# A change to a kernel

A Trainium2 kernel in raw Bass. Each change is traced through the code before it is run; then its result is given, and at the end why.

## The inputs

From the reference program:

~~~python
D_MODEL = 1024
BATCH = 1
SEQ = 1024
DEPTH = 1
MIX_WIDTH = D_MODEL
ATTN_WIDTH = MIX_WIDTH // 2
POOL_WIDTH = MIX_WIDTH - ATTN_WIDTH
HEAD_DIM = 64
N_HEADS = ATTN_WIDTH // HEAD_DIM
POOL_WINDOWS = (2, 4, 8, 16)
N_POOL_GROUPS = len(POOL_WINDOWS)
POOL_GROUP = POOL_WIDTH // N_POOL_GROUPS
D_FF = 4 * D_MODEL
PLE_DIM = 256
Q_BLOCK = 128
LN_EPS = 1e-5
RMS_EPS = 1e-6
DN_ALPHA = float((2 * DEPTH) ** 0.25)
DN_BETA = float((8 * DEPTH) ** -0.25)
PROJ_WIDTH = 3 * ATTN_WIDTH + POOL_WIDTH
_first_inputs = first_inputs
_narrow_inputs = first_inputs
CHUNK = 64
MIX_WIDTH_2 = D_MODEL
CONV_CH = MIX_WIDTH_2 // 2
CONV_WIDTH = 31
CONV_GROUPS = 8
HGRN_WIDTH = MIX_WIDTH_2 - CONV_CH
HGRN_HEADS = 4
HGRN_DK = HGRN_WIDTH // HGRN_HEADS
HGRN_DV = HGRN_WIDTH // HGRN_HEADS
IN_COLS = 2 * CONV_CH + 4 * HGRN_WIDTH
D_FF_2 = 4 * D_MODEL
GN_EPS = 1e-5
_first_inputs_2 = second_inputs
_narrow_inputs_2 = second_inputs
N_MEM = 256
EPS = 1e-6
MLSTM_HEADS = 4
QKV_BLOCK = 4
def setup_inputs(seed=0):
    out = dict(first_inputs(seed))
    for name, value in second_inputs(seed + 1).items():
        if name != "x":
            out[name + "_2"] = value
    for name, value in third_inputs(seed + 2).items():
        if name != "x":
            out[name + "_3"] = value
    return out
def setup_inputs(seed=0):
    import zlib
    import numpy as np
    out = dict(_drawn_inputs(seed))
    spreads = {}
    factors = {'g_norm_3': 2.792, 'conv_b_3': 10.27, 'g_head_3': 5.899, 'g_mem_3': 2.978}
    for name, (base, spread) in spreads.items():
        noise = np.random.default_rng([zlib.crc32(name.encode()), seed]).standard_normal(out[name].shape)
        drawn = base * np.exp(spread * noise) if base else spread * noise
        out[name] = __import__('jax').numpy.asarray(drawn.astype(out[name].dtype))
    for name, factor in factors.items():
        out[name] = (out[name] * factor).astype(out[name].dtype)
    return out
~~~

## The kernel

This version passes the check below. Parts that the changes do not touch are left out, as marked.

~~~python
import numpy as np
import concourse.bass as bass
import concourse.mybir as mybir
F32 = mybir.dt.float32
F32R = mybir.dt.float32r
ALU = mybir.AluOpType
ACT = mybir.ActivationFunctionType
AX = mybir.AxisListType
P = 128
S = 1024
D = 1024
NT = S // P
NK = D // P
HALF = 512
COLS = 512
NBANK = 4
# ... lines 17 to 23 left out
LN_EPS = 1e-5
# ... lines 25 to 28 left out
class Link:
    def __init__(self, sem):
        self.sem, self.n = sem, 0
# ... lines 32 to 35 left out
class Weights:
    def __init__(self, nc, sem):
        self.loaded = [sem("weights_loaded_0"), sem("weights_loaded_1")]
        self.mm_done = sem("mm_done")
        self.bank_free = sem("bank_free")
        self.issued = 0
        self.used = 0
        self.outs = 0
        self.ends = []
# ... lines 45 to 55 left out
def chunk(w, c, rows=0):
    return w[rows:rows + D, c * COLS:(c + 1) * COLS].rearrange("(k p) n -> p k n", p=P)
def pe_chunk(pe, m, lhs, rhs, n_out, wait_before=None):
    wt = m.wt
# ... lines 60 to 62 left out
    for g in range(n_out):
        G = wt.outs
# ... lines 65 to 74 left out
def pe_feature_chunk(pe, m, xT, width=S, **kw):
# ... lines 76 to 79 left out
def pe_token_chunk(pe, m, xT, tiles=NT, **kw):
# ... lines 81 to 83 left out
def low_part(m, dve, hi, x):
    return dve.tensor_tensor(m.parts(x), x, m.parts(hi).bitcast(F32), ALU.subtract)
def split_products(m, pe, out, lhs, rhs, first, last):
    pe.matmul(out, m.parts(lhs[0]), m.parts(rhs[0]), start=first, stop=False)
    pe.matmul(out, m.parts(lhs[0]), m.parts(rhs[1]), start=False, stop=False)
    return pe.matmul(out, m.parts(lhs[1]), m.parts(rhs[0]), start=False, stop=last)
# ... lines 90 to 95 left out
def split_first(dve, m, x, x_high, n, w_high):
    split_operand(dve, m, x[:, :, 0:HALF], x_high[:, :, 0:HALF])
    split_weights(dve, m, n, w_high)
    split_operand(dve, m, x[:, :, HALF:S], x_high[:, :, HALF:S])
def high_of(x_high, k, lo, hi):
    return x_high(k, lo, hi) if callable(x_high) else x_high[:, k, lo:hi]
def pe_split_chunk(pe, m, x, x_high, w_high, at, feature, first=False, wait_before=None, halves_first=False):
    wt = m.wt
    slot = m.wbuf[:, wt.used % 2]
    for g in range(8):
        pe.wait_ge(m.split_done, at - 1 if first and g == 0 else at)
        G = wt.outs
# ... lines 108 to 122 left out
    wt.used += 1
def quarter(t, h):
    return t[:, 4 * h:4 * h + 4, :].rearrange("p a (b n) -> p (a b) n", n=COLS)
def ln_stats(dve, m, i, src, link):
    link(dve, dve.bn_stats(m.stats[:, i % 2, 0, :], src[:, 0:HALF]))
    link(dve, dve.bn_stats(m.stats[:, i % 2, 1, :], src[:, HALF:D]))
    return dve.bn_aggr(m.mv[:, i % 2, :], m.stats[:, i % 2])
# ... lines 130 to 137 stand in the diff
        m.dve_link.n += 1
        dve.bn_stats(st[:, 0, :], x[:, 0:HALF]).then_inc(m.dve_link.sem, 1)
        m.dve_link(dve, dve.bn_stats(st[:, 1, :], x[:, HALF:D]))
        dve.bn_aggr(mv[:, 0:2], st.rearrange("p a b -> p (a b)")).then_inc(self.var_ready, 1)
    def rows(self, dve, i):
        m, x = self.m, self.m.X[:, i, :]
        mv = m.mv[:, i % 2]
        dve.wait_ge(self.root_ready, i + 1)
        m.dve_link(dve, dve.reciprocal(mv[:, 3:4], mv[:, 2:3]))
        dve.tensor_scalar(x, x, mv[:, 0:1], mv[:, 3:4], ALU.subtract, ALU.mult).then_inc(self.rows_ready, 1)
    def tile(self, i):
# ... lines 149 to 156 stand in the diff
            self.rows(dve, i - 1)
        if i >= self.LOW_LAG:
            self.low(dve, i - self.LOW_LAG)
        if i == NT - 1:
# ... lines 161 to 166 stand in the diff
            dve.wait_ge(m.gb_in, self.gb_at)
        m.dve_link(dve, dve.scalar_tensor_tensor(x, x, ALPHA, m.gb[:, 0, :], op0=ALU.mult, op1=ALU.mult))
        m.dve_link(dve, dve.scalar_tensor_tensor(x, m.gb[:, 1, :], ALPHA, x, op0=ALU.mult, op1=ALU.add))
    def tensor(self, pe, i):
        m = self.m
        pe.wait_ge(self.rows_ready, i + 1)
        for g in range(2):
            if i >= 1:
                pe.wait_ge(self.copied, 2 * i + g - 1)
# ... lines 176 to 178 left out
            t.then_inc(self.turned, 1)
    LAG = 3
    def tensor_before(self, g):
        if g >= self.LAG:
            self.tensor(self.m.pe, g - self.LAG)
# ... lines 184 to 189 stand in the diff
        act.wait_ge(self.var_ready, i + 1)
        act.activation(mv[:, 2:3], mv[:, 1:2], ACT.Sqrt, bias=m.eps_col(self.eps)).then_inc(self.root_ready, 1)
    def scalar_copy(self, act, i):
        m = self.m
        for k in range(NK):
            if k % 4 == 0:
                act.wait_ge(self.turned, 2 * i + k // 4 + 1)
            ins = act.activation(m.xT[:, k, i * P:(i + 1) * P], m.bank[:, 6 + k // 4, (k % 4) * P:(k % 4 + 1) * P],
                                 ACT.Identity, scale=self.gain[:, k:k + 1], bias=self.offset[:, k:k + 1])
            if k % 4 == 3:
                ins.then_inc(self.copied, 1)
        act.wait_ge(self.copied, 2 * i + 2)
        act.activation(m.parts(self.hi(i)), self.tile(i), ACT.Copy).then_inc(self.high, 1)
# ... lines 203 to 222 left out
def split_piece(dve, m, n, hi, j):
    if j == 0:
        dve.wait_ge(m.wt.loaded[n % 2], 16 * (n // 2 + 1))
    x, h = m.wbuf[:, n % 2, 2 * j:2 * j + 2, :], hi[:, 2 * j:2 * j + 2, :]
    m.dve_link(dve, high_part(m, dve, h, x))
    return low_part(m, dve, h, x)
def add_product(dve, m, i, n, base):
    x = m.X[:, i, n * COLS:(n + 1) * COLS]
# ... lines 231 to 237 stand in the diff
                lambda i: halves[:, i // 4, :, (i % 4) * P:(i % 4 + 1) * P])
# ... lines 239 to 244 stand in the diff
    with nc.Block() as block:
        @block.sync
        def _(sp):
# ... lines 248 to 250 left out
            norm.gb_at = m.gb_count
# ... lines 252 to 254 left out
        def _(pe):
            def products(c, before=None):
                slot = m.wbuf[:, (n0 + c) % 2]
                for g in range(NT):
                    G = wt.outs
# ... lines 260 to 275 left out
        def _(dve):
# ... lines 277 to 280 left out
            def add(i, n):
                G = base + NT * n + i
                c = slice(n * COLS, (n + 1) * COLS)
                old = m.R[4][:, 4 + i, c] if i < 4 else m.X[:, i, c]
                dve.wait_ge(wt.mm_done, G + 1)
                dve.scalar_tensor_tensor(m.X[:, i, c], old, ALPHA, m.bank[:, G % NBANK, :], op0=ALU.mult,
# ... lines 287 to 289 left out
            for i in range(NT):
                add(i, 1)
# ... lines 292 to 305 stand in the diff
    UP, DOWN = 8, 16
    OUTS = UP + DOWN
# ... lines 308 to 316 stand in the diff
        self.split_count = 0
    def place(self, n0, base):
        m = self.m
        self.n0, self.base = n0, base
        assert base % NBANK == 0
        self.slot = [(n0 + c) % 2 for c in range(2)]
        self.loaded0 = [16 * ((n0 + c) // 2) for c in range(2)]
        self.w_low = [m.wbuf[:, self.slot[c]] for c in range(2)]
        m.wt.plan([self.UP, self.DOWN] * self.PARTS)
# ... lines 326 to 342 left out
    def square(self, act, j, g):
        m = self.m
        act.wait_ge(m.wt.bank_free, NBANK + self.base + self.OUTS * j + g + 1)
        act.activation(self.h_place(self.h_low, g), self.relu_of, ACT.Square).then_inc(self.squared, 1)
# ... lines 347 to 357 left out
    def split_w(self, dve, c, j, n=None):
        dve.wait_ge(self.m.wt.loaded[self.slot[c]], self.loaded0[c] + 16 * (j + 1))
        self.split(dve, self.w_low[c], self.w_high[c], n, self.w_split)
    def lead_tensor(self, pe, n):
        tail = self.early
        if n == 0:
            pe.wait_ge(tail.x_low, 4)
            pe.wait_ge(tail.w_low_done, 4)
        self.up(pe, 0, n)
    def lead_vector(self, dve, n):
        if n == 0:
            dve.sem_inc(self.high_ready, 3)
# ... lines 370 to 376 stand in the diff
            self.split_h(dve, 0, n - 1)
# ... lines 378 to 393 stand in the diff
    if ada is not None:
        ada_in, ada_done, ada_out = m.sem("ada_in"), m.sem("ada_done"), m.sem("ada_out")
        ada_step = m.sem("ada_step")
        ada_k = ada.rearrange("(h k p) (j n) -> j h p k n", p=P, h=2, n=ADA)
# ... lines 398 to 400 left out
    with nc.Block() as block:
        @block.sync
        def _(sp):
# ... lines 404 to 434 left out
            else:
                sp.wait_ge(F.squared, 2 + UP * parts)
            tail.sync(sp)
            wt.load(sp, m.wbuf, following[0])
            if x_spill is not None:
# ... lines 440 to 442 left out
            wt.load(sp, m.wbuf, following[1])
        @block.tensor
        def _(pe):
# ... lines 446 to 456 stand in the diff
                    i, n = g // 2, g % 2
                    if before and n == 0:
                        before(i)
                    if g % 8 == 0:
                        pe.wait_ge(F.h_ready, UP * j + 4 * (g // 8) + 4)
                    pe.wait_ge(wt.bank_free, base + OUTS * j + UP + g + 1)
                    for k in range(COLS // P):
                        mm = split_products(m, pe, m.bank[:, g % NBANK, :],
                                            [h[:, k, i * P:(i + 1) * P] for h in (F.h_high, F.h_low)],
# ... lines 466 to 474 stand in the diff
            wt.outs += OUTS * parts
            tail.tensor(pe)
        @block.vector
        def _(dve):
            def down(j, g, first=False):
                i, n = g // 2, g % 2
                x = acc[:, i, n * COLS:(n + 1) * COLS]
                dve.wait_ge(wt.mm_done, base + OUTS * j + UP + g + 1)
                if first:
# ... lines 484 to 495 stand in the diff
                        F.split_w(dve, 1, j, h0 + 2)
                F.split_h(dve, j, UP - 1, h0 + UP)
# ... lines 498 to 512 stand in the diff
                        ahead(g // 2)
# ... lines 514 to 526 stand in the diff
            up_part(j)
            tail.vector_before(dve)
            for i in range(NT):
                down(j, 2 * i)
                down(j, 2 * i + 1)
                if x_spill is not None:
                    dve.wait_ge(x_back[i], 16)
                dve.wait_ge(wt.bank_free, NBANK + base + OUTS * j + UP + 2 * i + 2)
                tail.vector(dve, i)
# ... lines 536 to 547 stand in the diff
                F.square(act, parts - 1, g)
            tail.scalar(act)
        if ada is not None:
            @block.gpsimd
            def _(pool):
                def part(j):
# ... lines 554 to 572 left out
class NormTail:
    splits_x = False
    def __init__(self, m, norm, g, b):
        self.m, self.norm, self.g, self.b = m, norm, g, b
        m.norm_2 = norm
    def sync(self, sp):
        load_gb(sp, self.m, self.g, self.b)
        self.norm.gb_at = self.m.gb_count
    def vector_before(self, dve):
        pass
    def vector(self, dve, i):
# ... lines 584 to 620 stand in the diff
    mod_rows = m.mod_rows
    n_col = ADA // P
    with nc.Block() as block:
        @block.sync
        def _(sp):
            def spill(i):
                sp.wait_ge(tail.x_ready, i + 1)
                sp.dma_start(a.x_spill[i], m.X[:, i, :]).then_inc(m.spilled, 16)
            sp.dma_start(p_rows, a.p[0, 0].rearrange("(i p) n -> p i n", p=P)).then_inc(p_in, 16)
            sp.dma_start(w_ple, a.w_ple[0].rearrange("(k p) n -> p k n", p=P)).then_inc(p_in, 16)
# ... lines 631 to 642 left out
        def _(pe):
            def turn_p():
                pe.wait_ge(p_in, 32)
                for k in range(2):
                    for half in range(2):
                        n = 2 * k + half
                        if n >= 2:
                            pe.wait_ge(copied, n - 1)
                        for i in range(4):
                            t = pe.transpose(m.bank[:, 6 + n % 2, i * P:(i + 1) * P],
                                             p_rows[:, 4 * half + i, k * P:(k + 1) * P], m.ident)
                        t.then_inc(turned, 1)
            def ple(q):
                c, g = ORDER[q]
                if q >= 2:
                    pe.wait_ge(ple_free, q - 1)
                for k in range(2):
                    mm = pe.matmul(m.bank[:, 4 + q % 2, :], p_T[:, k, g * P:(g + 1) * P],
                                   w_ple[:, k, c * COLS:(c + 1) * COLS], start=(k == 0), stop=(k == 1))
                mm.then_inc(ple_done, 1)
            def modulation(n):
                j0, j1 = mod_sets[n]
                pe.wait_ge(parts_in, 16 * n + 16)
                for j in range(j0, j1):
                    for i in range(n_col):
# ... lines 668 to 699 stand in the diff
                tail.turn(pe, 4 + n)
                V.lead_tensor(pe, n)
        @block.vector
        def _(dve):
            def take(q):
                c, i = ORDER[q]
                x = m.X[:, i, c * COLS:(c + 1) * COLS]
                dve.wait_ge(gate_ready, q + 1)
                dve.wait_ge(ple_done, q + 1)
                dve.tensor_tensor(gate[q % 4], gate[q % 4], m.bank[:, 4 + q % 2, :], ALU.mult).then_inc(ple_free, 1)
                dve.wait_ge(ple_free, q + 1)
                m.dve_link(dve, dve.tensor_tensor(x, x, gate[q % 4], ALU.add))
                dve.sem_inc(gated, 1)
            def modulation(n):
                c0, c1 = n_col * mod_sets[n][0], n_col * mod_sets[n][1]
                dve.wait_ge(mod_done, n + 1)
                m.dve_link(dve, dve.tensor_tensor(m.mod[:, c0:c1], m.bank[:, 7, c0:c1], m.cols("b_ada", c0, c1 - c0), ALU.add))
                at, g = ((8, "g_pre_mix"), (32, "g_pre_ffn"))[n]
                part = m.mod[:, at:at + 8]
                m.dve_link(dve, dve.scalar_tensor_tensor(part, part, 1.0, m.cols(g, 0, 8), op0=ALU.add, op1=ALU.mult))
            residual = m.norm_2.residual
# ... lines 721 to 729 left out
            def norm(i):
# ... lines 731 to 757 left out
            norm(7)
# ... lines 759 to 762 left out
        @block.scalar
        def _(act):
            for n in range(4):
# ... lines 766 to 794 stand in the diff
                if n < 2:
                    tail.scalar_copy(act, NT - 2 + n)
                V.lead_scalar(act, n)
class Tail:
    LAG = 3
    splits_x = False
    def __init__(self, m, name, kind, gain, offset, gate=None, at=1):
        self.m, self.kind, self.gain, self.offset, self.gate, self.name = m, kind, gain, offset, gate, name
        self.stat_ready, self.root_ready, self.x_ready, self.x_root, self.rows_ready, self.turned, self.copied = (
            m.sem(f"{name}_{s}") for s in ("stat_ready", "root_ready", "x_ready", "x_root", "rows_ready", "turned", "copied"))
        self.xh, self.junk = [m.R[4][:, at + b, :] for b in range(2)], [m.R[4][:, at + 2 + b, :] for b in range(2)]
# ... lines 806 to 811 left out
        self.splits_x, self.lead, self.w_n, self.hi, self.w_high = True, lead, n, hi, w_high
        self.x_high, self.x_low, self.w_high_done, self.w_low_done = (
            m.sem(f"{self.name}_{s}") for s in ("x_high", "x_low", "w_high", "w_low"))
    def tile(self, i):
        return self.m.xT[:, :, i * P:(i + 1) * P]
# ... lines 817 to 837 left out
    def to_low(self, dve, i):
        dve.wait_ge(self.x_high, i + 1)
        low_part(self.m, dve, self.hi(i), self.tile(i)).then_inc(self.x_low, 1)
# ... lines 841 to 867 left out
    def norm(self, dve, i, gain, offset):
# ... lines 869 to 920 left out
    def scalar_copy(self, act, i):
        m = self.m
        for k in range(NK):
            if k % 4 == 0:
                act.wait_ge(self.turned, 2 * i + k // 4 + 1)
            ins = act.activation(m.xT[:, k, i * P:(i + 1) * P], m.bank[:, 6 + k // 4, (k % 4) * P:(k % 4 + 1) * P],
                                 ACT.Identity, scale=self.gain[:, k:k + 1],
                                 bias=self.offset[:, k:k + 1] if self.offset is not None else 0.0)
            if k % 4 == 3:
                ins.then_inc(self.copied, 1)
    def scalar(self, act, between=None):
        for i in range(NT + 2):
            if i < NT:
                self.scalar_first(act, i)
                if between:
                    between(i)
            if i >= 2:
                self.scalar_copy(act, i - 2)
            if i < NT:
                act.wait_ge(self.x_ready, i + 1)
                self.mean_square(act, self.m.X[:, i, :], i, self.m.xroot[:, i % 2], self.x_root)
            elif self.splits_x:
                self.lead.lead_scalar(act, i - NT)
        if self.splits_x:
            self.lead.lead_scalar(act, 2)
# ... lines 946 to 948 left out
class FirstProjection:
    def __init__(self, m):
        self.m, self.early = m, None
    def place(self, n0, base, w_high):
        self.n0, self.base, self.w_high = n0, base, w_high
    def product(self, pe, n):
        m, half, tile = self.m, n // 4, n % 4
        pe.wait_ge(m.wt.bank_free, self.base + n + 1)
        for k in range(NK):
            w = [t[:, k, tile * P:(tile + 1) * P] for t in (self.w_high, m.wbuf[:, self.n0 % 2])]
            v = [t[:, k, half * HALF:(half + 1) * HALF] for t in (self.x_high, m.xT)]
            mm = split_products(m, pe, m.bank[:, (self.base + n) % NBANK, :], w, v, k == 0, k == NK - 1)
        mm.then_inc(m.wt.mm_done, 1)
    def lead_tensor(self, pe, n):
        if n == 0:
            pe.wait_ge(self.early.x_low, 4)
            pe.wait_ge(self.early.w_low_done, 4)
        self.product(pe, n)
class FirstValues(FirstProjection):
# ... lines 968 to 972 left out
    def lead_scalar(self, act, n):
        self.take(act, n)
def project_2(nc, m, a, V, following):
    wt = m.wt
    wt.plan([8] * 6)
    base = wt.outs
    val, gate = m.R[2][:, 0:4, :], m.R[2][:, 4:8, :]
    q, fl, iv, g = m.R[3][:, 0:4, :], m.R[3][:, 4:8, :], m.i2, m.R[4][:, 4:8, :]
    irow = m.gb[:, 0, 0:HALF]
    irow_in, gated, tap = m.sem("b_i_in"), m.sem("conv_input"), m.sem("conv_tap")
    spare = m.extra[:].rearrange("p (k n) -> p k n", n=COLS)
    x_high, w_high = m.X, [None, quarter(m.R[4], 1), spare, quarter(m.R[4], 0), quarter(m.R[4], 1), spare]
    n0, split0 = wt.used, m.splits
    assert base == V.base and n0 == V.n0
    LEAD, TAKEN = 4, 3
# ... lines 988 to 1056 left out
def group_norm_and_hgrn(nc, m, a):
    wt = m.wt
    y, cv, hg = m.R[2][:, 4:8, :], m.R[2][:, 0:4, :], m.R[2][:, 4:8, :]
    q, sig, g = m.R[3][:, 0:4, :], m.R[3][:, 4:8, :], m.R[4][:, 4:8, :]
    W, X = m.R[1], m.X
    ex = m.extra[:].rearrange("p (b s) -> p b s", s=S)
    QS, E = [ex[:, b, :] for b in (0, 1)], [ex[:, b, :] for b in (2, 3)]
# ... lines 1064 to 1421 left out
def mix_out_2(nc, m, a, following, F):
    wt = m.wt
    tail = Tail(m, "post_mix", "gated rms", m.mod[:, 32:40], m.mod[:, 24:32], gate=m.gb[:, 0, :], at=0)
# ... lines 1425 to 1431 stand in the diff
        @block.sync
        def _(sp):
            wt.load(sp, m.wbuf, following[0])
            for i in range(NT):
                sp.wait_ge(tail.x_ready, i + 1)
                sp.dma_start(a.x_spill[i], m.X[:, i, :]).then_inc(m.mix_out[i // 4], 16)
            wt.load(sp, m.wbuf, following[1])
        @block.tensor
        def _(pe):
            pe_split_chunk(pe, m, m.R[2], x_high, w_high[0], split0 + 3, False,
                           wait_before=lambda g: pe.wait_ge(m.split_done, split0 + 4) if g == 4 else None)
            pe_split_chunk(pe, m, m.R[2], x_high, w_high[1], split0 + 5, False, wait_before=tail.tensor_before)
            tail.tensor(pe)
        @block.vector
        def _(dve):
# ... lines 1447 to 1452 left out
            for n in range(2):
                for i in range(NT):
                    G = base + 8 * n + i
# ... lines 1456 to 1471 left out
class FirstQueries(FirstProjection):
# ... lines 1473 to 1480 left out
    def lead_scalar(self, act, n):
        if n == 0:
            act.wait_ge(self.m.half_out[0], 16 * (NT + 4))
        self.take(act, n)
    def lead_vector(self, dve, n):
        pass
def project_attention(nc, m, a, Q, following):
    wt = m.wt
    wt.plan([8] * 4)
    base = wt.outs
# ... lines 1491 to 1495 left out
    tables_in, swapped, turned = m.sem("rope_tables_in"), m.sem("rope_swapped"), m.sem("rope_turned")
    spare = m.extra[:].rearrange("p (k n) -> p k n", n=COLS)
    w_high = [None, quarter(m.R[3], 0), quarter(m.R[3], 1), quarter(m.R[4], 0)]
    n0, split0 = wt.used, m.splits
    LEAD, TAKEN = 4, 3
    with nc.Block() as block:
# ... lines 1502 to 1510 left out
        part = lambda u: Q.dest(m, u)
# ... lines 1512 to 1566 left out
def dilated_attention(nc, m, a, chunks, following):
    wt = m.wt
# ... lines 1569 to 1574 left out
    F = Names()
    F.n0, F.base, F.split0 = wt.used, wt.outs, m.splits
# ... lines 1577 to 1582 left out
    F.feature = [f for _, f in chunks]
# ... lines 1584 to 1586 left out
    F.high = [[spare[:, j, :] for j in range(NK)], rest]
# ... lines 1588 to 1591 left out
    tab, s_done, max_ready, exp_ready, scaled, turned, copied, o_done, y_ready = (
        m.sem(f"da_{x}") for x in ("table_in", "scores", "max", "exp", "scaled", "turned", "copied", "out_done", "out"))
    F.w_high_ready, F.w_split, staged, m.stage_out = (
        m.sem("da_w_high_ready"), m.sem("da_w_split"), m.sem("da_staged"), [m.sem(f"da_stage_out_{b}") for b in range(2)])
# ... lines 1596 to 1767 left out
    wt = m.wt
    wt.plan([4, MEM_T, 8])
    base = wt.outs
    qx, y, yd = m.R[2][:, 0:4, :], m.R[2][:, 4:8, :], m.R[3][:, 4:8, :]
    y_high = m.R[1]
    w_high = [m.extra[:].rearrange("p (k n) -> p k n", n=COLS), quarter(m.R[3], 0)]
# ... lines 1774 to 1780 left out
    rows, turned, copied, s_done, max_ready, exp_ready, p_ready, w_turned, w_copied, o_done = (
        m.sem(f"xa_{x}") for x in ("rows", "turned", "copied", "scores", "max", "exp",
                                   "weights", "w_turned", "w_copied", "out_done"))
    qx_in, zx_in, zx_ready = m.sem("xa_qx_in"), m.sem("xa_zx_in"), m.sem("xa_zx_ready")
    gated, y_split, w_split = m.sem("xa_gated"), m.sem("xa_y_split"), m.sem("xa_w_split")
    scale = 128 ** -0.5
    m.xm_in = m.sem("xa_xm_in")
    n0 = wt.used
    LAG = 4
# ... lines 1790 to 1842 left out
            def product(g):
                G = wt.outs
                pe.wait_ge(w_split, 4)
                pe.wait_ge(y_split, g + 1)
                if g < NT - LAG:
                    pe.wait_ge(wt.bank_free, NBANK + G)
                else:
                    pe.wait_ge(exp_ready, NT)
                t = slice(g * P, (g + 1) * P)
                for k in range(NK):
                    low = yd[:, k, t] if k < 4 else y[:, k - 4, t]
                    mm = split_products(m, pe, m.bank[:, product_bank(g), :], [y_high[:, k, t], low],
                                        [w[:, k, :] for w in (w_high[0], m.wbuf[:, n0 % 2])], k == 0, k == NK - 1)
                mm.then_inc(wt.mm_done, 1)
                wt.outs += 1
# ... lines 1858 to 1998 left out
    wt = m.wt
    wt.plan([8])
    base = wt.outs
# ... lines 2002 to 2016 left out
    s.gates, s.split, s.abs = m.sem("mx_gates"), m.sem("mx_split"), m.sem("mx_abs")
# ... lines 2018 to 2023 left out
    s.v_ready, s.gates_done, s.spilled = (
        m.sem("ml_v_ready"), m.sem("ml_gates_done"), [m.sem(f"ml_spilled_{b}") for b in range(2)])
    s.sx_ready = m.sem("ml_sx_ready")
    w_high = quarter(m.R[3], 0)
    n0, split0 = wt.used, m.splits
# ... lines 2029 to 2244 left out
    wt = m.wt
    wt.plan([8] * 2)
    base = wt.outs
    n0, split0 = wt.used, m.splits
# ... lines 2249 to 2252 left out
    w_low = m.wbuf[:, n0 % 2]
    w_high = [v[:, :, 0:COLS], m.extra[:].rearrange("p (k n) -> p k n", n=COLS)]
# ... lines 2255 to 2284 left out
    s.av, s.gated, s.upd, s.state = m.sem("mx_av"), m.sem("mx_gated"), m.sem("mx_upd"), m.sem("mx_state")
    s.sx_in, s.z_in = [m.sem(f"mx_sx_in_{b}") for b in range(2)], [m.sem(f"mx_z_in_{b}") for b in range(2)]
    s.var_ready, s.root, s.shifted, s.normed = (
        m.sem("mx_var_ready"), m.sem("mx_root"), m.sem("mx_shifted"), m.sem("mx_normed"))
    s.h_turned, s.headed, s.skipped, s.y_ready = (
        m.sem("mx_h_turned"), m.sem("mx_headed"), m.sem("mx_skipped"), m.sem("mx_y_ready"))
    s.y_high, s.y_split, s.w_high, s.w_split = (
        m.sem("mx_y_high"), m.sem("mx_y_split"), m.sem("mx_w_high"), m.sem("mx_w_split"))
# ... lines 2293 to 2484 left out
            def after(n):
                if n >= M_HEADS + 1 and n % M_HEADS == 1:
                    roots(n // M_HEADS - 1)
                if NORM <= n < N + NORM:
                    norm(n - NORM)
                if TURN <= n < N + TURN:
                    head(n - TURN)
                if n >= 14 and n % M_HEADS == 2:
                    y_to_high((n - 14) // M_HEADS)
                if 24 <= n < 28:
                    w_to_high(n - 24)
# ... lines 2496 to 2658 left out
    wt = m.wt
    slot, high = m.wbuf[:, (F.n0 + c) % 2], F.high[c % 2]
# ... lines 2661 to 2677 left out
        mm = split_products(m, pe, m.bank[:, 6 + n % 2, :], w, v, k == 0, k == NK - 1)
    mm.then_inc(wt.mm_done, 1)
def embed_attention_1(nc, m, a, following):
    wt = m.wt
    wt.plan([8, 6, 6, 8, 12])
    q, k, v, u, mixT = m.q1, m.k1, m.v1, m.u1, m.mixT
    X, lo, hi = m.R[0], m.R[1], m.R[4]
# ... lines 2685 to 2688 left out
    PW = 3 * P
    by_k = lambda t: t.rearrange("p (k n) -> p k n", n=PW)
    spare = by_k(ex[:, 0:NK * PW])
    early = [by_k(m.R[2][:, at:at + 2, :].rearrange("p a b -> p (a b)")[:, 0:4 * PW]) for at in (2, 6)]
# ... lines 2693 to 2710 left out
    parts = [(n + odd, c) for n, (gi, t, _) in enumerate(units) if n % 2 == 0 for c in range(t // 4, -1, -1) for odd in range(2)]
# ... lines 2712 to 2746 left out
    var_ready, root_ready, rows_ready, turned_x, high_x, low_x = (
        m.sem(f"b1_{x}") for x in ("var_ready", "root_ready", "rows_ready", "x_turned", "x_high", "x_low"))
    w_split = m.sem("b1_w_split")
    s = Names()
    s.z_done, s.capped, s.z_free, s.both_ready = (m.sem(f"a1_{x}") for x in ("z_done", "capped", "z_free", "sigmoids_ready"))
    s.weights, s.turned, s.copied, s.av_done = (m.sem(f"a1_{x}") for x in ("weights", "turned", "copied", "values_done"))
# ... lines 2753 to 3175 left out
        for part in (0, half):
# ... lines 3177 to 3195 left out
        def sem(name):
            return nc.alloc_semaphore(name)
# ... lines 3198 to 3200 left out
        m.sem, m.pe = sem, nc.tensor
        m.wt = Weights(nc, sem)
# ... lines 3203 to 3208 left out
        m.parts = lambda ap: bass.AP(split_view[ap.tensor.name], ap.offset, ap.ap)
        m.R = [sb_split(f"region{r}", NK, S) for r in range(5)]
        m.wbuf = sb_split("weight_chunks", 2, NK, COLS)
# ... lines 3212 to 3219 left out
        m.bank = nc.alloc_psum_tensor("banks", [P, 8, HALF], F32)
        m.gb_in, m.gb_count = sem("gain_offset_in"), 0
        m.dve_link, m.act_link, m.pool_link = Link(sem("vector_link")), Link(sem("scalar_link")), Link(sem("gpsimd_link"))
# ... lines 3223 to 3251 left out
        m.spilled, m.x_back = sem("x_spilled"), sem("x_back")
        m.half_out = [m.spilled, sem("x_upper_half_out")]
        m.mix_out = [sem(f"x_after_mix_out_{b}") for b in range(2)]
        a.x_spill = nc.dram_tensor("x_spill", (NT, P, D), F32, kind="Internal").ap()
        m.cols = lambda name, k, n: m.col[:, where[name] + k:where[name] + k + n]
# ... lines 3257 to 3259 left out
    m.X, m.xT, m.Y = m.R[0], m.R[1], m.R[3]
# ... lines 3261 to 3263 left out
    m.R[a], m.R[b] = m.R[b], m.R[a]
    name_regions(m)
def stages(nc, m, a):
# ... lines 3267 to 3282 stand in the diff
    nc.all_engine_barrier()
    group_norm_and_hgrn(nc, m, a)
    spare = m.extra[:].rearrange("p (k n) -> p k n", n=COLS)
    x_high = m.R[2]
    ff_2 = FeedForward(m, "ffn2", lambda half, k: x_high[:, k, half * HALF:(half + 1) * HALF], [spare, quarter(m.R[4], 1)],
# ... lines 3288 to 3292 left out
    queries.early, queries.x_high = tail_2, m.R[2]
# ... lines 3294 to 3311 left out
    a.w_up, a.w_down, a.ln2_g = t["w_up"][0], t["w_down"][0], t["ln2_g"][0]
    a.ln2_b, a.w_ple_gate, a.ln3_g = t["ln2_b"][0], t["w_ple_gate"][0], t["ln3_g"][0]
    a.ln3_b, a.c_2, a.w_ada_2 = t["ln3_b"][0], t["c_2"][0], t["w_ada_2"][0]
    a.b_ada_2, a.g_pre_mix_2, a.w_in_2 = t["b_ada_2"][0], t["g_pre_mix_2"][0], t["w_in_2"][0]
# ... lines 3316 to 3360 left out
~~~

## The check

Each version is built for the chip and then run in the instruction-level simulator with its race detector on. The run must end, and the outputs must be finite and agree with the reference within bounds. A version can fail by a data race, a semaphore race, a deadlock, NaN or inf, wrong values, a read of memory that it has not written, or a refusal by the build. The simulator fills memory that was never written with NaN and refuses most reads of bytes that still belong to an earlier tile. The race detector takes semaphore waits and drains, with what follows from them, as order. Queue order serves between TensorE's matmuls and transposes, except in the row-tile case below; on another engine it does not order a compute instruction's write after an earlier compute instruction's read, whatever the distance. It also counts as data races, when nothing orders them, two engines on one PSUM bank and 32-partition quadrant, reads included; two matmuls from different row tiles of one tiling mode into one bank and quadrant; and two Pool instructions in which different Q7 cores both read or both write the same 16 partitions, the cores being counted from each operand's start partition. A wait on an engine's compute instruction covers its earlier compute instructions. Most reads of SBUF or PSUM bytes last written under another tensor's name are refused, padding included.

## Change 1, to the kernel above

~~~diff
--- before.py
+++ after.py
@@ -130,8 +130,8 @@
 class Norm:
     def __init__(self, m, name, eps, gain, offset, hi):
         self.m, self.eps, self.gain, self.offset, self.hi = m, eps, gain, offset, hi
-        self.var_ready, self.root_ready, self.rows_ready, self.turned, self.copied, self.high = (
-            m.sem(f"{name}_{s}") for s in ("var_ready", "root_ready", "rows_ready", "turned", "copied", "high"))
+        self.var_ready, self.root_ready, self.rows_ready, self.turned, self.copied, self.high, self.x_low, self.w_low_done = (
+            m.sem(f"{name}_{s}") for s in ("var_ready", "root_ready", "rows_ready", "turned", "copied", "high", "x_low", "w_low"))
     def statistics(self, dve, i):
         m, x = self.m, self.m.X[:, i, :]
         st, mv = m.stats[:, i % 2], m.mv[:, i % 2]
@@ -149,8 +149,10 @@
         return self.m.xT[:, :, i * P:(i + 1) * P]
     def low(self, dve, i):
         dve.wait_ge(self.high, i + 1)
-        low_part(self.m, dve, self.hi(i), self.tile(i))
+        low_part(self.m, dve, self.hi(i), self.tile(i)).then_inc(self.x_low, 1)
     LOW_LAG = 4
+    def split_first(self, dve, n, w_high, j):
+        split_piece(dve, self.m, n, w_high, j).then_inc(self.w_low_done, 1)
     def vector(self, dve, i):
         self.statistics(dve, i)
         if i >= 1:
@@ -161,6 +163,8 @@
             self.rows(dve, i)
             for n in range(NT - self.LOW_LAG, NT):
                 self.low(dve, n)
+                if n > NT - self.LOW_LAG:
+                    self.lead.lead_vector(dve, n - NT + self.LOW_LAG - 1)
     def residual(self, dve, i):
         m, x = self.m, self.m.X[:, i, :]
         if i == 0:
@@ -184,6 +188,18 @@
     def tensor_rest(self, pe):
         for i in range(NT - self.LAG, NT):
             self.tensor(pe, i)
+            self.lead.lead_tensor(pe, i - NT + self.LAG)
+        if self.lead.LEAD > self.LAG:
+            self.lead.lead_tensor(pe, self.LAG)
+    def scalar(self, act):
+        self.scalar_root(act, 0)
+        for i in range(NT):
+            if i + 1 < NT:
+                self.scalar_root(act, i + 1)
+            self.scalar_copy(act, i)
+            if i > NT - self.LAG:
+                self.lead.lead_scalar(act, i - NT + self.LAG - 1)
+        self.lead.lead_scalar(act, self.LAG - 1)
     def scalar_root(self, act, i):
         m = self.m
         mv = m.mv[:, i % 2]
@@ -231,7 +247,7 @@
     G = base + i
     dve.wait_ge(m.wt.mm_done, G + 1)
     return dve.tensor_tensor(x, x, m.bank[:, G % NBANK, :], ALU.add)
-def mix_out_1(nc, m, a, following):
+def mix_out_1(nc, m, a, following, F):
     wt = m.wt
     halves = m.R[3][:].rearrange("p (h a) (b n) -> p h (a b) n", h=2, b=2)
     norm = Norm(m, "ln1", LN_EPS, m.cols("ln1_g", 0, 8), m.cols("ln1_b", 0, 8),
@@ -239,6 +255,8 @@
     m.norm_1 = norm
     wt.plan([8, 8])
     base = wt.outs
+    F.early, norm.lead = norm, F
+    F.place(wt.used + 2, base + 16)
     x_high, w_high = m.R[1], [quarter(m.R[4], 0), m.extra[:].rearrange("p (k n) -> p k n", n=COLS)]
     n0 = wt.used
     ready = m.sem("mix_out_1_w_split")
@@ -292,14 +310,10 @@
                 dve.wait_ge(wt.bank_free, NBANK + base + NT + i + 1)
                 norm.vector(dve, i)
                 if 1 < i < 6:
-                    split_piece(dve, m, n0 + 2, w_high[0], i - 2)
+                    norm.split_first(dve, n0 + 2, w_high[0], i - 2)
         @block.scalar
         def _(act):
-            norm.scalar_root(act, 0)
-            for i in range(NT):
-                if i + 1 < NT:
-                    norm.scalar_root(act, i + 1)
-                norm.scalar_copy(act, i)
+            norm.scalar(act)
 def down_chunk(w, j):
     return w[j * COLS:(j + 1) * COLS, :].rearrange("(k p) (h n) -> p k h n", p=P, h=2)
 class FeedForward:
@@ -308,9 +322,9 @@
     PARTS = D_FF // COLS
     LEAD, LEAD_OUT = 4, 3
     def __init__(self, m, name, x_high, w_high, h, acc, early=None):
-        self.m, self.name, self.acc, self.early = m, name, acc, early
-        self.high_ready, self.x_split, self.w_split, self.squared, self.h_ready = (
-            m.sem(f"{name}_{x}") for x in ("high_ready", "x_split", "w_split", "squared", "h_ready"))
+        self.m, self.name, self.acc, self.early, self.spilled = m, name, acc, early, False
+        self.high_ready, self.w_split, self.squared, self.h_ready = (
+            m.sem(f"{name}_{x}") for x in ("high_ready", "w_split", "squared", "h_ready"))
         self.x_high, self.w_high = x_high, w_high
         self.h_low, self.h_high = h[:, 0:4, :], h[:, 4:8, :]
         self.relu_of = m.cst[:, 2:6, :].rearrange("p a n -> p (a n)")
@@ -370,7 +384,7 @@
             dve.sem_inc(self.w_split, 1)
             self.split_count = 3
         self.relu(dve, 0, n)
-        if n == 1:
+        if n == 1 and self.spilled:
             for b in range(2):
                 dve.wait_ge(self.m.mix_out[b], 16 * 4)
         if n:
@@ -378,16 +392,15 @@
     def lead_scalar(self, act, n):
         if n == 0:
             act.sem_inc(self.squared, 2)
-            act.wait_ge(self.m.mix_out[0], 16 * 4)
+            if self.spilled:
+                act.wait_ge(self.m.mix_out[0], 16 * 4)
         self.square(act, 0, n)
 def feed_forward(nc, m, F, w_up, w_down, following, tail, x_spill=None, ada=None, split_before=None):
     wt = m.wt
     UP, DOWN, OUTS, parts = F.UP, F.DOWN, F.OUTS, F.PARTS
-    if F.early is None:
-        F.place(wt.used, wt.outs)
     n0, base, slot, acc = F.n0, F.base, F.slot, F.acc
     assert wt.issued == n0 + 2 and wt.used == n0 and wt.outs == base
-    lead, lead_out = (F.LEAD, F.LEAD_OUT) if F.early is not None else (0, 0)
+    lead, lead_out = F.LEAD, F.LEAD_OUT
     up_k = w_up.rearrange("(k p) n -> p k n", p=P)
     down_k = w_down.rearrange("(j k p) (h n) -> j p k h n", p=P, k=COLS // P, h=2)
     x_back = [m.sem(f"{F.name}_x_back_{i}") for i in range(NT)] if x_spill is not None else None
@@ -446,11 +459,8 @@
             def part(j, first=0, before=None):
                 pe.wait_ge(F.w_split, 2 * j + 1)
                 for g in range(first, UP):
-                    if lead:
-                        if g == 4 and first:
-                            pe.wait_ge(F.early.x_low, NT)
-                    else:
-                        pe.wait_ge(F.x_split, g // 4 + 1)
+                    if g == 4 and first:
+                        pe.wait_ge(F.early.x_low, NT)
                     F.up(pe, j, g)
                 pe.wait_ge(F.w_split, 2 * j + 2)
                 for g in range(DOWN):
@@ -466,9 +476,8 @@
                                             [w[1][:, 2 * k + n, :] for w in (F.w_high, F.w_low)],
                                             k == 0, k == COLS // P - 1)
                     mm.then_inc(wt.mm_done, 1)
-            if lead:
-                part(0, lead)
-            with pe.Fori(1 if lead else 0, parts - 1) as j:
+            part(0, lead)
+            with pe.Fori(1, parts - 1) as j:
                 part(j)
             part(parts - 1, 0, tail.tensor_before)
             wt.used += 2 * parts
@@ -484,12 +493,10 @@
                     dve.tensor_copy(x, m.bank[:, g % NBANK, :]).then_inc(wt.bank_free, 1)
                 else:
                     dve.tensor_tensor(x, x, m.bank[:, g % NBANK, :], ALU.add).then_inc(wt.bank_free, 1)
-            def up_part(j, after=None):
+            def up_part(j):
                 h0 = 3 + 10 * j
                 for g in range(UP):
                     F.relu(dve, j, g)
-                    if after:
-                        after(g)
                     if g:
                         F.split_h(dve, j, g - 1, h0 + g - 1 + (g > 2))
                     if g == 2:
@@ -498,15 +505,13 @@
             def up_rest():
                 for g in range(lead_out, UP):
                     F.relu(dve, 0, g)
+                    if split_before and g > lead_out:
+                        split_before.residual(dve, g - lead_out - 1)
                     F.split_h(dve, 0, g - 1)
                     if g == lead_out:
                         F.split_w(dve, 1, 0)
                 F.split_h(dve, 0, UP - 1)
                 assert F.split_count == 12
-            if split_before:
-                dve.sem_inc(F.high_ready, 3)
-                dve.sem_inc(F.x_split, 2)
-                dve.sem_inc(F.w_split, 1)
             def down_part(j, ahead=None, first=False):
                 for g in range(DOWN):
                     if ahead and g % 2 == 0:
@@ -514,13 +519,12 @@
                     down(j, g, first)
                     if g == 7:
                         F.split_w(dve, 0, j + 1, 3 + 10 * j + 9)
-            if lead:
-                up_rest()
+            up_rest()
+            if split_before:
+                down_part(0, lambda i: split_before.residual(dve, i) if i > UP - lead_out - 2 else None)
+            else:
                 down_part(0, first=True)
-            if split_before:
-                up_part(0, lambda g: split_before.residual(dve, g - 5) if g > 4 else None)
-                down_part(0, lambda i: split_before.residual(dve, i) if i > 2 else None)
-            with dve.Fori(1 if split_before or lead else 0, parts - 1) as j:
+            with dve.Fori(1, parts - 1) as j:
                 up_part(j)
                 down_part(j)
             j = parts - 1
@@ -536,12 +540,9 @@
                 tail.vector_after(dve, i)
         @block.scalar
         def _(act):
-            if lead:
-                for g in range(lead_out, UP):
-                    F.square(act, 0, g)
-            else:
-                act.sem_inc(F.squared, 2)
-            with act.Fori(1 if lead else 0, parts - 1) as j:
+            for g in range(lead_out, UP):
+                F.square(act, 0, g)
+            with act.Fori(1, parts - 1) as j:
                 for g in range(UP):
                     F.square(act, j, g)
             for g in range(UP):
@@ -584,37 +585,66 @@
         self.norm.vector(dve, i)
     def vector_after(self, dve, i):
         if 1 < i < 6:
-            split_piece(dve, self.m, self.m.wt.used, quarter(self.m.R[4], 0), i - 2)
+            self.norm.split_first(dve, self.m.wt.used, quarter(self.m.R[4], 0), i - 2)
     def tensor_before(self, g):
         self.norm.tensor_before(g)
     def tensor(self, pe):
         self.norm.tensor_rest(pe)
     def scalar(self, act):
-        self.norm.scalar_root(act, 0)
-        for i in range(NT):
-            if i + 1 < NT:
-                self.norm.scalar_root(act, i + 1)
-            self.norm.scalar_copy(act, i)
-def per_layer_embedding(nc, m, a, following, V):
+        self.norm.scalar(act)
+class FirstGates:
+    LEAD = 3
+    ORDER = [(0, 0), (0, 1), (0, 2), (0, 3), (1, 0), (0, 4), (1, 1), (0, 5),
+             (1, 2), (0, 6), (1, 3), (0, 7), (1, 4), (1, 5), (1, 6), (1, 7)]
+    def __init__(self, m, n0, base):
+        self.m, self.n0, self.base = m, n0, base
+        self.x_high, self.w_high = m.R[3], [quarter(m.R[4], h) for h in range(2)]
+        self.gate = [m.R[2][:, 6 + b // 2, b % 2 * HALF:(b % 2 + 1) * HALF] for b in range(4)]
+        self.gate_ready, self.gated = m.sem("ple_gate_ready"), m.sem("ple_gated")
+    def product(self, pe, q):
+        m, (c, g) = self.m, self.ORDER[q]
+        pe.wait_ge(m.wt.bank_free, self.base + q + 1)
+        for k in range(NK):
+            mm = split_products(m, pe, m.bank[:, (self.base + q) % NBANK, :], [t[:, k, g * P:(g + 1) * P] for t in (self.x_high, m.xT)],
+                                [w[:, k, :] for w in (self.w_high[c], m.wbuf[:, (self.n0 + c) % 2])], k == 0, k == NK - 1)
+        mm.then_inc(m.wt.mm_done, 1)
+    def gate_out(self, act, q):
+        m = self.m
+        act.wait_ge(m.wt.mm_done, self.base + q + 1)
+        if q >= 4:
+            act.wait_ge(self.gated, q - 3)
+        act.activation(self.gate[q % 4], m.bank[:, (self.base + q) % NBANK, :], ACT.Sigmoid).then_inc(self.gate_ready, 1)
+        act.wait_ge(self.gate_ready, q + 1)
+        act.sem_inc(m.wt.bank_free, 1)
+    def lead_tensor(self, pe, n):
+        if n == 0:
+            pe.wait_ge(self.early.w_low_done, 4)
+        pe.wait_ge(self.early.x_low, n + 1)
+        self.product(pe, n)
+    def lead_vector(self, dve, n):
+        pass
+    def lead_scalar(self, act, n):
+        self.gate_out(act, n)
+def per_layer_embedding(nc, m, a, G, following, V):
     wt = m.wt
     tail = Tail(m, "ln3", "layer norm", m.mod[:, 8:16], m.mod[:, 0:8], at=0)
     tail.xh, tail.junk = ([m.extra[:, (2 * n + b) * D:(2 * n + b + 1) * D] for b in range(2)] for n in range(2))
-    x_high, w_high = m.R[3], [quarter(m.R[4], h) for h in range(2)]
-    ORDER = [(0, 0), (0, 1), (0, 2), (0, 3), (1, 0), (0, 4), (1, 1), (0, 5),
-             (1, 2), (0, 6), (1, 3), (0, 7), (1, 4), (1, 5), (1, 6), (1, 7)]
+    x_high, w_high, ORDER = G.x_high, G.w_high, G.ORDER
     AHEAD = 12
     wt.plan([AHEAD, 16 - AHEAD])
     base, n0, split0 = wt.outs, wt.used, m.splits
+    assert base == G.base and n0 == G.n0
     V.early = tail
     V.place(n0 + 2, base + 16, w_high[0])
     tail.split_ahead(V, V.n0, lambda i: x_high[:, :, i * P:(i + 1) * P], w_high[0])
-    p_in, turned, copied, ple_done, ple_free, gate_ready, gated = (m.sem(f"ple_{x}") for x in (
-        "p_in", "turned", "copied", "done", "bank_free", "gate_ready", "gated"))
+    p_in, turned, copied, ple_done, ple_free = (m.sem(f"ple_{x}") for x in (
+        "p_in", "turned", "copied", "done", "bank_free"))
+    gate_ready, gated = G.gate_ready, G.gated
     p_rows = m.R[2][:, 0:2, :].rearrange("p a (b n) -> p (a b) n", n=PLE)
     gb = m.R[2][:, 0:2, :]
     p_T = m.R[2][:, 2:4, :]
     w_ple = m.R[2][:, 4:6, :]
-    gate = [m.R[2][:, 6 + b // 2, b % 2 * HALF:(b % 2 + 1) * HALF] for b in range(4)]
+    gate = G.gate
     gb_in = m.sem("ple_gain_offset_in")
     parts_in, mod_done = m.mod_in, m.sem("ple_mod_done")
     mod_sets = [(0, 5), (5, 8)]
@@ -668,32 +698,23 @@
                         mm = pe.matmul(m.bank[:, 7, n_col * j + i:n_col * j + i + 1], mod_rows[:, j - j0, i * P:(i + 1) * P],
                                        m.ones[:, 0:1], start=True, stop=True, skip_group_check=True)
                 mm.then_inc(mod_done, 1)
-            def product(q):
-                c, g = ORDER[q]
-                pe.wait_ge(wt.bank_free, base + q + 1)
-                for k in range(NK):
-                    mm = split_products(m, pe, m.bank[:, (base + q) % NBANK, :], [t[:, k, g * P:(g + 1) * P] for t in (x_high, m.xT)],
-                                        [w[:, k, :] for w in (w_high[c], m.wbuf[:, (n0 + c) % 2])], k == 0, k == NK - 1)
-                mm.then_inc(wt.mm_done, 1)
-            pe.wait_ge(wt.loaded[n0 % 2], 16 * (n0 // 2 + 1))
             TURN_BEFORE = {8: 0, 10: 1, 12: 2, 14: 3}
-            for q in range(16):
-                if q == 2:
+            pe.wait_ge(G.early.x_low, NT)
+            modulation(0)
+            for q in range(G.LEAD, 16):
+                if q == 4:
                     turn_p()
-                if q == 3:
                     pe.wait_ge(copied, 4)
-                    modulation(0)
-                    for n in range(3):
+                    for n in range(4):
                         ple(n)
-                if q == 4:
                     pe.wait_ge(m.split_done, split0 + 1)
                 if q == 5:
                     modulation(1)
-                if q >= 3:
+                if q >= 4:
                     ple(q)
                 if q in TURN_BEFORE:
                     tail.turn(pe, TURN_BEFORE[q])
-                product(q)
+                G.product(pe, q)
             wt.used += 2
             wt.outs += 16
             for n in range(4):
@@ -766,29 +787,22 @@
                 act.wait_ge(turned, n + 1)
                 act.activation(p_T[:, n // 2, (n % 2) * HALF:(n % 2 + 1) * HALF], m.bank[:, 6 + n % 2, :],
                                ACT.Copy).then_inc(copied, 1)
-            def gate_out(q):
-                act.wait_ge(wt.mm_done, base + q + 1)
-                if q >= 4:
-                    act.wait_ge(gated, q - 3)
-                act.activation(gate[q % 4], m.bank[:, (base + q) % NBANK, :], ACT.Sigmoid).then_inc(gate_ready, 1)
-                act.wait_ge(gate_ready, q + 1)
-                act.sem_inc(wt.bank_free, 1)
             def square(i):
                 act.wait_ge(tail.x_ready, i + 1)
                 tail.mean_square(act, m.X[:, i, :], i, m.xroot[:, i % 2], tail.x_root)
-            for q in range(5):
-                gate_out(q)
+            for q in range(G.LEAD, 5):
+                G.gate_out(act, q)
             for i in range(4):
-                gate_out(5 + 2 * i)
+                G.gate_out(act, 5 + 2 * i)
                 tail.scalar_first(act, i)
                 if i >= 2:
                     tail.scalar_copy(act, i - 2)
                 square(i)
-                gate_out(6 + 2 * i)
+                G.gate_out(act, 6 + 2 * i)
             for i in range(4, NT):
                 tail.scalar_first(act, i)
                 if i < NT - 1:
-                    gate_out(9 + i)
+                    G.gate_out(act, 9 + i)
                 tail.scalar_copy(act, i - 2)
                 square(i)
             for n in range(3):
@@ -1425,7 +1439,7 @@
     x_high, w_high = m.R[1], [m.extra[:].rearrange("p (k n) -> p k n", n=COLS), quarter(m.R[4], 1)]
     wt.plan([8, 8])
     base, split0 = wt.outs, m.splits
-    F.early = tail
+    F.early, F.spilled = tail, True
     F.place(wt.used + 2, base + 16)
     tail.split_ahead(F, wt.used + 2, lambda i: m.R[2][:, :, i * P:(i + 1) * P], F.w_high[0])
     with nc.Block() as block:
@@ -3267,16 +3281,17 @@
     up1 = [chunk(a.w_up, 0), down_chunk(a.w_down, 0)]
     own = nc.snapshot_sems()
     embed_attention_1(nc, m, a, [chunk(a.w_out, c) for c in range(2)])
-    mix_out_1(nc, m, a, up1)
     x_halves = m.R[3][:].rearrange("p (h a) (b n) -> p h (a b) n", h=2, b=2)
     ff_1 = FeedForward(m, "ffn1", lambda half, k: x_halves[:, half, k, :], [quarter(m.R[4], c) for c in range(2)], m.R[2], m.X)
+    mix_out_1(nc, m, a, up1, ff_1)
+    gates = FirstGates(m, ff_1.n0 + 2 * ff_1.PARTS, ff_1.base + ff_1.OUTS * ff_1.PARTS)
+    norm_2 = Norm(m, "ln2", LN_EPS, m.cols("ln2_g", 0, 8), m.cols("ln2_b", 0, 8), lambda i: gates.x_high[:, :, i * P:(i + 1) * P])
+    gates.early, norm_2.lead = norm_2, gates
     feed_forward(nc, m, ff_1, a.w_up, a.w_down, [chunk(a.w_ple_gate, c) for c in range(2)],
-                 NormTail(m, Norm(m, "ln2", LN_EPS, m.cols("ln2_g", 0, 8), m.cols("ln2_b", 0, 8),
-                                  lambda i: m.R[3][:, :, i * P:(i + 1) * P]), a.ln2_g, a.ln2_b),
-                 ada=a.w_ada_2, split_before=m.norm_1)
+                 NormTail(m, norm_2, a.ln2_g, a.ln2_b), ada=a.w_ada_2, split_before=m.norm_1)
     values = FirstValues(m)
     values.x_high, values.val = m.R[3], m.R[2][:, 0:4, :]
-    per_layer_embedding(nc, m, a, [chunk(a.w_in_2, c) for c in range(2)], values)
+    per_layer_embedding(nc, m, a, gates, [chunk(a.w_in_2, c) for c in range(2)], values)
     trade_regions(m, 0, 3)
     project_2(nc, m, a, values, [chunk(a.w_out_2, c) for c in range(2)])
     nc.clear_and_free_semaphores(nc.allocated_since(own))
~~~

### Trace

1. Hunks in order.
- `Norm`: new semaphores `x_low` and `w_low_done`. `low` increments the first, new `split_first` the second.
- `Norm.vector(7)`: adds `lead.lead_vector(0..2)`.
- `tensor_rest` and new `scalar`: add lead products and lead activations.
- `mix_out_1`: takes `F`, places it at `base + 16`, sets `norm.lead`.
- `FeedForward` and `feed_forward`: `x_split` goes, the lead path becomes unconditional, waits on `mix_out` depend on `spilled`, residuals move into `up_rest`.
- `FirstGates`: takes over gate products and sigmoids. The first three run in the feed-forward's tail.
- `per_layer_embedding`: `modulation(0)` moves ahead of `turn_p()`, which moves from q == 2 to q == 4. Banks 4 to 7 and 0 to 3 are touched.
- `mix_out_2`: sets `spilled`. `stages`: reorders construction.

2. Does the lead of `ff_1` hang in `mix_out_1`? PE order is tensor(5), lead 0, tensor(6), lead 1, tensor(7), lead 2, lead 3. Lead 0 needs `x_low` 4 and `w_low_done` 4. `x_low` 4 comes from `low(3)`, which runs in `vector(7)` before any `lead_vector`. `w_low_done` 4 comes after `vector(5)`. `low(3)` needs `high` 4, which is `scalar_copy(3)`. None of these needs lead 0. Then DVE does low(4), low(5), relu 0, low(6), relu 1, low(7), relu 2. low(6) needs ACT's copy(6), hence tensor(6), which follows lead 0 only. ACT does root(7), copy(6), square 0, copy(7), square 1, square 2. Square 0 needs relu 0, which DVE issues before low(6). If relu 0 needs the `squared` increment of 2, that follows copy(6), which needs nothing from relu 0. No cycle.

3. Do the lead's writes hit live bytes? Square and `split_h` write R[2]. If the mix-out operand lies there (its place is left out), PE still issues all 16 products before tensor(5). The TensorE page says matmuls complete in program order, and square 0 follows relu 0, which waits for lead 0's `mm_done`. So every read of the products has ended. Lead banks are 0 to 3 and the transposes use 6 and 7. Lead 3 waits for `bank_free` at `base + 20`, meaning four initial plus all 16 adds.

4. Counts in `ff_1`. `F.place` runs after `wt.plan([8, 8])`, so the plan stays in sequence, with n0 + 2 and base + 16. PE continues with `part(0, 4)` and waits for `x_low` 8 at g = 4. `up_rest` covers relu 3 to 7, with residual(g - 4) at g = 4..7, so rows 0 to 3. `down_part(0, ...)` then calls residual for i > 3, rows 4 to 7, each ahead of its own `down`. All eight rows are done once and `first` stays False. Consistent.

5. Can ACT's `sem_inc(m.wt.bank_free, 1)` in the lead gates satisfy DVE's wait for `NBANK + base + OUTS * j + UP + 16`? PE's gate product 0 may start with downs 14 and 15 pending. But ACT reaches `lead_scalar(0)` at i = 6 only after `scalar_root(7)`, which waits for `var_ready` 8. That is `statistics(7)`, after both downs and after DVE's wait. The two sources are ordered.

6. Gate operands. Product 0 reads tile 0 of R[3] (`x_low` 1), xT and quarter 0 of R[4] (`w_low_done` 4). Gate buffers lie in R[2][:, 6:8], inside `h_high`. ACT waits for `mm_done` of a later product, so the down products have read it. ORDER's q = 0..3 all use c = 0, and q = 4 is the first to use `w_high[1]`, after `split_done`. Sound.

7. `per_layer_embedding` on PE is now: wait `x_low` 8, `modulation(0)`, product(3), then at q == 4 `turn_p()`. `modulation(0)` writes columns `n_col * j + i` of bank 7 from column 0, and increments `mod_done`. DVE answers with `dve.wait_ge(mod_done, n + 1)` and a `tensor_tensor` reading `m.bank[:, 7, c0:c1]`.

8. What does `turn_p` do to bank 7? For n = 1 (k = 0, half = 1) it transposes four blocks into `m.bank[:, 6 + n % 2, ...]`, which is bank 7, columns 0 to 511, over all partitions. Is PE held until DVE has read the modulation? The waits between are these:
- product(3): `bank_free >= base + 4`, met by the four initial credits and the downs of the previous block.
- `turn_p` start: `p_in >= 32`, from the two DMAs at the head of the sync queue.
- n = 1: none, as `copied` is awaited only for n >= 2.

None comes from DVE's read. `copied` comes from ACT's copies of the transposes. `ple_free` and `split_done` stand after `turn_p`.

9. Did the old order have a guard? It ran `turn_p()`, then `pe.wait_ge(copied, 4)`, then `modulation(0)`, so ACT's reads of bank 7 preceded the modulation. The later bank 7 writer, `modulation(1)`, came after waits on `ple_free` and `split_done`, both DVE work. The new order puts a bank 7 write right after the modulation, with no wait. The PSUM page says TensorE writing and VectorE reading one bank and quadrant is a collision whatever the columns. Here the columns overlap too, so the modulation could also be overwritten.

10. Could the omitted DVE lines close it? An order must show as a PE wait on DVE, and the printed PE stream from `modulation(0)` to the n = 1 transpose is complete. DVE's place for `modulation(0)` adds no PE wait between the two. Could a hang come first? The load counted by `parts_in` is partly left out. If it stood behind a wait for `turned`, PE would stop, but no printed line shows that.

11. The remaining order on PE: ple(0..3) at q == 4, where ple(2) needs `ple_free` 1 and ple(3) needs 2. Gates 0 to 2 were made in the lead. ACT drains four `turned` before gate 3. No cycle appears.

12. Weighing: leads, counts and residuals hold. The bank 7 write of `turn_p` against DVE's read of `modulation(0)` is unordered on every schedule, and the race detector should report it. Wrong modulation values or a hang on an unseen load wait rank below it. Forecast: a data race on PSUM.

Verdict before the run: it fails with a data race (chance of passing: 9 in 100).

### Result

The version failed with a data race.

~~~text
PsumBankConflict: PSUM bank conflict (core 0): DVE READ(banks) and the earlier PE WRITE(banks) both use PSUM bank 7, partitions 0-31, and nothing orders them: the earlier instruction is PE instruction #5249 and engine DVE is only synchronized with PE instructions through #5209.
Prior Instruction I-7396 :  PE Matmult out=[dt.float32@banks_set+3968:[[4096, 128], [1, 128]]] in=[dt.float32@constants_set:[[896, 128], [1, 128]], dt.float32@region2_set+1920:[[8192, 128], [1, 128]]] start_tensor_calc=True stop_tensor_calc=True is_transpose=True tile_size=(128, 128) tile_position=(0, 0)  update:S[ple_turned]++1
Current Instruction I-7980 : DVE TensorTensor wait:S[ple_mod_done]>=1 out=[dt.float32@modulation_set:[[48, 128], [1, 30]]] in=[dt.float32@banks_set+3584:[[4096, 128], [1, 30]], dt.float32@columns_set+16:[[372, 128], [1, 30]]] op=AluOpType.add  update:S[vector_link]++1
~~~

## Trying a fix

Steps 8 and 9 found it. PE #5249 is `turn_p`'s last n = 3 transpose; #5209 ends `modulation(0)`: 24 products and 16 transposes intervene. The repair must restore turns, `copied` 4, modulation; this needs no left-out DVE place.

~~~diff
--- before.py
+++ after.py
@@ -701,9 +701,9 @@
             TURN_BEFORE = {8: 0, 10: 1, 12: 2, 14: 3}
             pe.wait_ge(G.early.x_low, NT)
-            modulation(0)
             for q in range(G.LEAD, 16):
                 if q == 4:
                     turn_p()
                     pe.wait_ge(copied, 4)
+                    modulation(0)
                     for n in range(4):
                         ple(n)
~~~

All four turns and ACT's copies then precede `modulation(0)`, and DVE's wait on `mod_done` orders its read after them. The next printed bank 7 write, `modulation(1)`, follows waits on `split_done` and `ple_free` 3, as before the change. The turns need only `p_in` and ACT's copies, which stand first in its stream, so a hang is unlikely. The main risk is a second race elsewhere in this large change, in left-out lines, which the first message hid. Chance of passing: 77 in 100.

The patched version passed the check.

The run confirms that the restored order ends the conflict and that no hang shows; the patched version was not run on a chip. The patch cures the fault and gives up only the early place of `modulation(0)`. In "24 products and 16 transposes intervene", the sixteenth transpose is #5249 itself. The guard against `modulation(1)` still rests on DVE's left-out order. The old order is not the only repair, as "must restore" has it: a PE wait on DVE's read before `turn_p` could keep the early place, provided that nothing ahead of that read on DVE needs the turns, which the left-out lines would have to show.

## Why change 1 failed

One bank and quadrant may not be written by TensorE while VectorE reads it. The rule is in the message and in the Trainium skill's PSUM page, which has the collision even at disjoint columns. Before the change, `turn_p()` and the wait for all four `copied` stood ahead of `modulation(0)`.

A chip could give wrong results here too, if the two accesses meet in time. The i = 0 transposes could also overwrite the sums. Not run on a chip.

The trace in hindsight. The forecast was right. Steps 7 and 8 decided it: the PE stream was listed from `modulation(0)` to the transposes, and each wait was found not to come from DVE's read.

Step 9 is false in "right after the modulation, with no wait": `product(3)` and the waits for `bank_free` and `p_in` stand between, as step 8 lists; none of them follows DVE's read.

Step 8 follows n = 1. The message names n = 3, which also waits for `copied` 2, an ACT count, so the cause is the same.

Steps 3 and 10 lean on left-out lines. Step 10 is too narrow in "must show as a PE wait on DVE", since an order can also reach PE through a wait on another engine or a DMA; none of the waits listed in step 8 carries one. The result settles step 10's doubt: DVE's place gave no order, and no hang came first. The patched version settles the doubts about leads and counts for the simulator.

To carry over. When a change reorders producers that share a PSUM bank and quadrant, list every wait on the later writer's queue and check that one follows the other engine's read of that bank; a wait that served the old order may now stand on the wrong side.
